# A change to a kernel

A Trainium2 kernel in raw Bass. Each change is traced through the code before it is run; then its result is given, and at the end why.

## The inputs

From the reference program:

~~~python
D_MODEL = 1024
BATCH = 1
SEQ = 1024
DEPTH = 1
CHUNK = 64
SSM_GROUP = 16
D_SSM = D_MODEL // 4
SSM_GROUPS = D_SSM // SSM_GROUP
SSM_STATE = 64
DT_MIN = 0.001
DT_MAX = 0.1
D_POOL = D_MODEL // 2
POOL_WINDOWS = (2, 4, 8, 16)
POOL_GROUPS = len(POOL_WINDOWS)
POOL_GC = D_POOL // POOL_GROUPS
POOL_MAX = max(POOL_WINDOWS)
D_IN = D_SSM + D_POOL + 2 * D_MODEL
N_EXPERT_GROUPS = 4
EXPERTS_PER_GROUP = 8
N_EXPERTS = N_EXPERT_GROUPS * EXPERTS_PER_GROUP
TOP_K_FINE = 2
D_EXPERT = D_MODEL // 2
N_MOD = 6
EPS = 1e-6
kernel_name = "hybrid_s5_pool_hiermoe_block"
~~~

The reference program's inputs, by name, type and shape:

~~~text
x: float32 [1, 1024, 1024]
c: float32 [1, 1024]
w_mod: float32 [1, 1024, 6144]
b_mod: float32 [1, 6144]
norm1_g: float32 [1, 1024]
w_in: float32 [1, 1024, 2816]
b_in: float32 [1, 2816]
ssm_lam_re: float32 [1, 16, 64]
ssm_lam_im: float32 [1, 16, 64]
ssm_log_dt: float32 [1, 16]
ssm_b_re: float32 [1, 16, 64, 16]
ssm_b_im: float32 [1, 16, 64, 16]
ssm_c_re: float32 [1, 16, 16, 64]
ssm_c_im: float32 [1, 16, 16, 64]
ssm_d: float32 [1, 256]
ssm_w_glu: float32 [1, 256, 256]
ssm_b_glu: float32 [1, 256]
pool_w: float32 [1, 4, 128, 128]
pool_scale: float32 [1, 512]
w_proj_ssm: float32 [1, 256, 1024]
w_proj_pool: float32 [1, 512, 1024]
w_out: float32 [1, 1024, 1024]
norm2_g: float32 [1, 1024]
router_coarse_w: float32 [1, 1024, 4]
router_coarse_b: float32 [1, 4]
router_fine_w: float32 [1, 1024, 32]
router_fine_b: float32 [1, 32]
moe_w_gate: float32 [1, 32, 1024, 512]
moe_w_up: float32 [1, 32, 1024, 512]
moe_w_down: float32 [1, 32, 512, 1024]
norm_f_g: float32 [1024]
~~~

## The kernel

This version passes the check below. Parts that the changes do not touch are left out, as marked.

~~~python
from contextlib import ExitStack
import numpy as np
import concourse.bass as bass
from concourse import mybir
ALU = mybir.AluOpType
ACT = mybir.ActivationFunctionType
AX = mybir.AxisListType
F32 = mybir.dt.float32
I32 = mybir.dt.int32
ds = bass.ds
P = 128
D = 1024
SEQ = 1024
J = SEQ // P
KD = D // P
HALF = 512
D_SSM, D_POOL = 256, 512
G, CH, ST = 16, 16, 64
WINDOWS = (2, 4, 8, 16)
NG, EPG = 4, 8
NE = NG * EPG
# ... lines 22 to 28 stand in the diff
V_BMOD, V_N1, V_N2, V_BIN, V_PSC, V_BGLU, V_C, V_ROWS = 0, 48, 56, 64, 86, 90, 92, 100
A_UT = 0
A_WRING = 8192
A_BT = 11264
# ... lines 33 to 41 left out
A_WOUT = A_POOL
A_ROUTE = A_WOUT + 8192
ARENA = A_SIN + 2048
def program(nc, a):
    ctx = ExitStack()
    sems = {}
    def sem(name):
        if name not in sems:
            sems[name] = ctx.enter_context(nc.semaphore(name))
        return sems[name]
    def sb(name, shape, dt=F32):
        return ctx.enter_context(nc.sbuf_tensor(name, shape, dt))
# ... lines 54 to 70 stand in the diff
        ypos = sb("ypos", [P, 2 * J], I32)
        def ar(off, n):
            return arena[:, off:off + n]
        h = H[:, :].rearrange("p (j d) -> p j d", j=J)
        uT = ar(A_UT, 8192).rearrange("p (k t) -> p k t", k=KD)
        wring = [ar(A_WRING + 1536 * s, 1536) for s in range(2)]
        wgate = [w[:, 0:1024].rearrange("p (k n) -> p k n", k=KD) for w in wring]
        wproj = [w[:, 1024:1536].rearrange("p (k n) -> p k n", k=4) for w in wring]
        bT = ar(A_BT, 4096).rearrange("p (g t) -> p g t", g=4)
        merged = ar(A_MERGED, 8192).rearrange("p (k t) -> p k t", k=KD)
        wsp = ar(A_WSP, 6144).rearrange("p (k n) -> p k n", k=KD)
        pool_buf = [ar(A_POOL + 1032 * i, 1032).rearrange("p (j c) -> p j c", j=J) for i in range(3)]
        cos_t = ar(A_COS, 2048).rearrange("p (g c) -> p g c", g=G)
        Xs = ar(A_COS, 2064).rearrange("p (g c) -> p g c", g=G)
        Tm = ar(A_T, 2048).rearrange("p (g n) -> p g n", g=G)
        CA = ar(A_CA, 2304).rearrange("p (g t h) -> p g t h", g=G, t=9)
        BPT = ar(A_BPT, 2048).rearrange("p (g n) -> p g n", g=G)
        yT = ar(A_BPT, 2048).rearrange("p (k t) -> p k t", k=2)
        sin_t = ar(A_SIN, 2048).rearrange("p (g c) -> p g c", g=G)
        zT = ar(A_SIN, 2048).rearrange("p (k t) -> p k t", k=2)
        modw = [ar(A_BT, 2048), ar(A_BT + 2048, 2048), ar(A_TMP, 2048)]
        modw = [m.rearrange("p (k n) -> p k n", k=KD) for m in modw]
        wout = ar(A_WOUT, 8192).rearrange("p (k n) -> p k n", k=KD)
        BP = ar(A_UT, 2048).rearrange("p (g n) -> p g n", g=G)
        ptmp = ar(A_UT + 2048, 2304)
        K0 = arena[0:CH, A_UT + 4352:A_UT + 8192].rearrange("p (g n) -> p g n", g=G)
        B_st, B_sw, C_st, C_sw = (work[:, 256 * i:256 * i + 256].rearrange("p (g h) -> p g h", g=G) for i in range(4))
        C_rows = work[:, 1024:1536].rearrange("p (s b n) -> p s b n", s=2, b=2)
        lam_rows = work[0:G, 1536:1792].rearrange("p (s n) -> p s n", s=2)
        pw_re = work[:, 1792:1936].rearrange("p (g t) -> p g t", g=G)
        pw_im = work[:, 1936:2080].rearrange("p (g t) -> p g t", g=G)
        Bb_st = work[:, 2080:2336].rearrange("p (g h) -> p g h", g=G)
        Bb_sw = work[:, 2336:2592].rearrange("p (g h) -> p g h", g=G)
        t16 = work[:, 2592:3456].rearrange("p (v g) -> p v g", g=G)
        vrows = ar(A_POOL, P)
        tab_tmp = ar(A_POOL + P, 1024).rearrange("p (g c) -> p g c", g=G)
# ... lines 107 to 111 left out
        SB = H[:, 6144:8192].rearrange("p (g c) -> p g c", g=G)
        Ysp = H[:, 4096:6144].rearrange("p (j g h) -> p j g h", j=J, g=G)
        gate1_bc, S2_bc, A2_bc = (work[:, 1024 * i:1024 * i + 1024] for i in range(3))
        slotw = [ar(12288 * s, 12288) for s in range(RING)]
# ... lines 116 to 133 stand in the diff
        ssq, rstd = small[:, 32:40], small[:, 40:48]
        half_neg = small[:, 48:49]
        phase_r8 = route[:, 0:16]
# ... lines 137 to 154 stand in the diff
        later = table(P)
        L = per_tile(NG + NE)
        rsc = table(8 * J).rearrange("p (v j) -> p v j", j=J)
        falling = table(EPG)
        g_hot, cdiff, cexp = per_tile(NG), per_tile(NG), per_tile(NG)
        fsel4 = per_tile(NE).rearrange("p j (i g) -> p j i g", g=NG)
        fsel, fdiff = per_tile(EPG), table(J)
        hot = [per_tile(EPG), per_tile(EPG)]
        wpick = table(2 * J).rearrange("p (k j) -> p k j", k=2)
        pick = [per_tile(NE), per_tile(NE)]
        M_all, M_before = table(J * NE), table(J * NE)
# ... lines 166 to 173 stand in the diff
        oh_hi = table(2 * J * MAX_TILES).rearrange("p (i s) -> p i s", s=MAX_TILES)
        wsave = small[:, 56:72].rearrange("p (k j) -> p k j", k=2)
        x_v = a["x"].rearrange("b (c j) d -> (b c) j d", j=J)
        out_v = a["out"].rearrange("b (c j) d -> (b c) j d", j=J)
        u2_v = u2_rows.rearrange("(c j) d -> c j d", j=J)
# ... lines 179 to 186 left out
        GP0 = D_SSM + D_POOL + D
# ... lines 188 to 190 left out
        def bcast(ap, n):
            return ap.rearrange("(o n) -> o n", o=1).to_broadcast([P, n]) if len(ap.shape) == 1 else ap.to_broadcast([P, n])
        wglu = sb("wglu", [P, 2 * D_SSM])[:, :].rearrange("p (k n) -> p k n", k=2)
        wpool = sb("wpool", [P, 4 * P])[:, :].rearrange("p (k n) -> p k n", k=4)
        NMOD1 = 2 * D // MODC
        NMOD = 6 * D // MODC
        FREE_NE = NE - RING
        def stand(eng, name):
            eng.sem_inc(sem("stood_" + name), 1)
        block = ctx.enter_context(nc.Block())
        @block.sync
        def _(sp):
            def load(dst, src, name):
                sp.dma_start(dst, src).then_inc(sem(name), 16)
            at = 0
            for name in ("b_mod", "norm1_g", "norm2_g", "b_in", "pool_scale", "ssm_b_glu", "c"):
                src = rows128(a[name])
                load(vrows[at:at + src.shape[0], :], src, "vrows_in")
                at += src.shape[0]
            for s, name in enumerate(("ssm_lam_re", "ssm_lam_im")):
                for half in range(2):
                    load(lam_rows[:, s, ST * half:ST * half + ST],
                         a[name].rearrange("l g p -> (l g) p"), "ssm_in")
            load(t16[:, 0, :], bcast(a["ssm_log_dt"], G), "ssm_in")
# ... lines 215 to 220 left out
            for q in range(4):
                load(h[:, 2 * q:2 * q + 2, :], x_v[:, 2 * q:2 * q + 2, :], f"x_in{q}")
            for i in range(NMOD1):
                if i >= RING:
                    sp.wait_ge(sem("modw_used"), i - RING + 1)
                load(modw[i % RING], wmod_v[:, :, MODC * i:MODC * i + MODC], f"modw_in{i % RING}")
            load(wsp[:, :, 0:D_SSM], win_v[:, :, 0:D_SSM], "wsp_in")
            load(wsp[:, :, D_SSM:768], win_v[:, :, D_SSM:768], "wsp_pool_in")
            load(d_bc, bcast(a["ssm_d"], D_SSM), "bias_in")
            load(bu_bc, bcast(a["b_in"][:, 0:D_SSM], D_SSM), "bias_in")
            for i in range(NMOD1, NMOD):
                sp.wait_ge(sem("modw_used"), i - RING + 1)
                load(modw[i % RING], wmod_v[:, :, MODC * i:MODC * i + MODC], f"modw_in{i % RING}")
            load(wglu, a["ssm_w_glu"].rearrange("l (k p) n -> p (l k) n", p=P), "wglu_in")
            load(wpool, a["pool_w"].rearrange("l g c d -> c (l g) d"), "wpool_in")
            load(rbias[:, 0:NG], bcast(a["router_coarse_b"], NG), "rbias_in")
            load(rbias[:, NG:NG + NE], bcast(a["router_fine_b"], NE), "rbias_in")
            def gate_weights(item, step2, s, wait):
                proj_v, nk, first = (wps_v, 2, GS0) if step2 else (wpp_v, 4, GP0)
                if wait is not None:
                    sp.wait_ge(sem("gate_mm"), wait)
                sp.dma_start(wgate[s], win_v[:, :, ds(item * 128 + (first - step2 * D), P)]).then_inc(sem(f"wring_in{s}"), 16)
                sp.dma_start(wproj[s][:, 0:nk, :], proj_v[:, :, ds(item * 128 - step2 * D, P)]).then_inc(sem(f"wproj_in{s}"), 16)
            for s in range(2):
                gate_weights(s, 0, s, None)
            with sp.Fori(1, KD // 2) as n:
                for s in range(2):
                    gate_weights(n * 2 + s, 0, s, n * 4 + (2 * s - 2))
            with sp.Fori(KD // 2, KD) as n:
                for s in range(2):
                    gate_weights(n * 2 + s, 1, s, n * 4 + (2 * s - 2))
            sp.wait_ge(sem("z_done"), 4)
            load(wout, wout_v, "wout_in")
            load(h, x_v, "x_again")
            load(u2t[0], bcast(a["norm2_g"], D), "n2_in")
            sp.wait_ge(sem("gate_mm"), 4 * KD)
            load(rw[:, :, 0:NG], a["router_coarse_w"].rearrange("l (k p) n -> p (l k) n", p=P), "rw_in")
            load(rw[:, :, NG:NG + NE], a["router_fine_w"].rearrange("l (k p) n -> p (l k) n", p=P), "rw_in")
            def load_expert(e, s):
                sp.dma_start(e_gate[s], eg_v[ds(e, 1)].rearrange("e p k n -> p (e k) n")).then_inc(sem(f"gateup_in{s}"), 16)
                sp.dma_start(e_up[s], eu_v[ds(e, 1)].rearrange("e p k n -> p (e k) n")).then_inc(sem(f"gateup_in{s}"), 16)
# ... lines 262 to 269 stand in the diff
            for s in range(2):
                sp.wait_ge(sem(f"u2_out{s}"), 16 * (J // 2))
            load_expert(2, 2)
            def next_expert(e, s):
                last = sp.value_load(tstart_i[0:1, ds(e - (RING - 1), 1)], min_val=1, max_val=MAX_TILES)
                sp.wait_ge(sem("tiles_done"), last)
                load_expert(e, s)
            with sp.Fori(1, NE // RING) as n:
                for s in range(RING):
# ... lines 279 to 284 stand in the diff
            def step(ins):
                own[0] += 1
                ins.then_inc(sem("pool_step"), 1)
                pool.wait_ge(sem("pool_step"), own[0])
            gp = nc.gpsimd
            gp.memset(ident[:, :], 0.0)
            gp.memset(ones[:, :], 1.0)
            gp.memset(half_neg, -0.5)
            gp.memset(nsgn, 1.0)
            step(gp.memset(sgn, -1.0))
            step(gp.memset(nsgn[ST:P, :], -1.0))
            step(gp.memset(sgn[ST:P, :], 1.0))
# ... lines 297 to 304 stand in the diff
                        allow_small_or_imprecise_dtypes=True)
            step(gp.memset(slot_tok[:, :], 0))
            for w in range(4):
                last = gp.tensor_scalar(pool_rcp[:, w], pool_rcp[:, w], float(WINDOWS[w]), None, ALU.min)
            last.then_inc(sem("consts_done"), 1)
            pool.wait_ge(sem("ms1_done"), 1)
            gp.tensor_tensor(rstd, rstd, half_neg.to_broadcast([P, J]), ALU.pow).then_inc(sem("rstd1_done"), 1)
            pool.wait_ge(sem("in_evac"), 12)
# ... lines 313 to 324 stand in the diff
                gp.tensor_tensor(rstd[:, j:j + 1], rstd[:, j:j + 1], half_neg, ALU.pow).then_inc(sem("rstd2_done"), 1)
            pool.wait_ge(sem("wout_done"), J)
            step(gp.memset(later, 1.0))
            gp.affine_select(out=later, in_=later, compare_op=ALU.is_gt, fill=0.0,
                             base=0, pattern=[[1, P]], channel_multiplier=-1).then_inc(sem("later_done"), 1)
            pool.wait_ge(sem("routed"), 1)
            for s in range(2):
                pool.wait_ge(sem(f"u2_out{s}"), 16 * (J // 2))
            gp.memset(idx_now[:, :], 0).then_inc(sem("x_rows_used"), 1)
# ... lines 334 to 344 stand in the diff
                    if t >= 2:
                        pool.wait_ge(sem("combined"), t - 1)
                    for k in range(2):
                        n = (2 * t + k) % 4
                        gp.indirect_dma_start(ycomb[n], None, y_rows, bass.IndirectOffsetOnAxis(
                            ap=ypos[:, J * k + t:J * k + t + 1], axis=0)).then_inc(sem(f"ycomb_in{n}"), 16)
                if t:
                    j = t - 1
                    pool.wait_ge(sem("ssq3_done"), j + 1)
                    step(gp.tensor_scalar(rstd[:, j:j + 1], ssq[:, j:j + 1], 1.0 / D, EPS, ALU.mult, ALU.add))
                    gp.tensor_tensor(rstd[:, j:j + 1], rstd[:, j:j + 1], half_neg, ALU.pow).then_inc(sem("rstd3_done"), 1)
        @block.tensor
        def _(pe):
            mm, tp = nc.tensor.matmul, nc.tensor.transpose
            def group(out, pairs):
                for i, (lhsT, rhs) in enumerate(pairs):
                    last = mm(out, lhsT, rhs, start=(i == 0), stop=(i == len(pairs) - 1))
                return last
            pe.wait_ge(sem("ident_done"), 1)
            pe.wait_ge(sem("vrows_in"), 16 * 7)
            tp(ps[:, 0, 0:V_ROWS], vrows[0:V_ROWS, :], ident[0:V_ROWS, 0:V_ROWS]).then_inc(sem("vec_mm"), 1)
            pe.wait_ge(sem("ssm_in"), 16 * 13)
            for s in range(2):
                tp(ps[:, 2, G * s:G * s + G], lam_rows[:, s, :], ident[0:G, 0:G])
            for s in range(2):
                for b in range(2):
                    last = tp(ps[:, 1, 256 * s + 128 * b:256 * s + 128 * b + 128], C_rows[:, s, b, :], ident[:, :])
            last.then_inc(sem("param_mm"), 1)
            def mod_columns(first, last_chunk, bank):
                for i in range(first, last_chunk):
                    pe.wait_ge(sem(f"modw_in{i % RING}"), 16 * (i // RING + 1))
                    for b in range(2):
                        last = group(ps[:, bank, 2 * i + b:2 * i + b + 1],
                                     [(modw[i % RING][:, k, 128 * b:128 * b + 128], csil[:, k:k + 1]) for k in range(KD)])
# ... lines 379 to 382 left out
            for g in range(G):
                last = mm(ps[0:CH, 2 + g // 4, 128 * (g % 4):128 * (g % 4) + 128], Bb_st[:, g, :], CA[:, g, 0:8, :],
# ... lines 385 to 406 left out
            def pool_project(gi):
# ... lines 408 to 410 left out
                for half in range(2):
                    group(ps[:, 4 + 2 * (gi % 2) + half, :],
                          [(wsp[:, k, col:col + 128], uT[:, k, HALF * half:HALF * half + HALF]) for k in range(KD)]).then_inc(sem("px_mm"), 1)
# ... lines 414 to 446 left out
            def gate_pair(n, step2):
                rhs, nk = (zT, 2) if step2 else (bT, 4)
                for s in range(2):
                    pe.wait_ge(sem(f"wring_in{s}"), n * 16 + 16 * (1 + 4 * step2))
                    pe.wait_ge(sem(f"wproj_in{s}"), n * 16 + 16 * (1 + 4 * step2))
                    for half in range(2):
# ... lines 453 to 456 left out
                        group(ps[:, 5 + 2 * half, :], [(wproj[s][:, k, :], rhs[:, k, cols]) for k in range(nk)]).then_inc(sem("proj_mm"), 1)
                        group(ps[:, 4 + 2 * half, :], [(wgate[s][:, k, :], uT[:, k, cols]) for k in range(KD)]).then_inc(sem("gate_mm"), 1)
# ... lines 459 to 470 left out
            for cb in range(2):
                for half in range(2):
                    for j in range(4):
                        last = tp(ps[:, 2 * cb + half, 128 * j:128 * j + 128],
                                  Ysp[:, 4 * half + j, 8 * cb:8 * cb + 8].rearrange("p g h -> p (g h)"), ident[:, :])
# ... lines 476 to 478 left out
            for ob in range(2):
                for half in range(2):
                    group(ps[:, 2 * ob + half, :], [(wglu[:, k, 128 * ob:128 * ob + 128], yT[:, k, HALF * half:HALF * half + HALF])
                                                   for k in range(2)]).then_inc(sem("glu_mm"), 1)
            pe.wait_ge(sem("z_done"), 4)
            with pe.Fori(0, KD // 2) as n:
                gate_pair(n, 1)
            pe.wait_ge(sem("mul_done"), 4 * KD + 2)
            for q in range(6):
                last = mm(ps[:, q, :], ones[:, :], work[:, HALF * q:HALF * q + HALF], start=True, stop=True)
# ... lines 489 to 492 left out
            for t in range(J + 2):
                if t < J:
                    if t >= 2:
                        pe.wait_ge(sem("h_psum_read"), 2 * (t - 1))
                    for half in range(2):
                        last = group(ps[:, 2 * (t % 2) + half, :],
                                     [(merged[:, k, 128 * t:128 * t + 128], wout[:, k, HALF * half:HALF * half + HALF]) for k in range(KD)])
                    last.then_inc(sem("wout_done"), 1)
                if 1 <= t <= J:
# ... lines 502 to 504 left out
                    for k in range(KD):
                        last = tp(ps[:, 4 + k // 4, 128 * (k % 4):128 * (k % 4) + 128], u2t[(t - 1) % 2][:, 128 * k:128 * k + 128], ident[:, :])
                    last.then_inc(sem("u2t_mm"), 1)
                if t >= 2:
                    j = t - 2
                    pe.wait_ge(sem("u2t_evac"), 2 * (j + 1))
                    group(ps[:, 6, (NG + NE) * j:(NG + NE) * (j + 1)],
                          [(u2T[j % 2][:, k, :], rw[:, k, :]) for k in range(KD)]).then_inc(sem("router_mm"), 1)
            pe.wait_ge(sem("picks_done"), 1)
# ... lines 514 to 570 stand in the diff
            act.wait_ge(sem("vec_done"), 1)
            fn(csil, vec[:, V_C:V_C + 8], ACT.Sigmoid).then_inc(sem("csig_done"), 1)
            for j in range(J):
# ... lines 574 to 576 left out
                fn(sg[:, :], h[:, j, :], ACT.Square, accum_out=ssq[:, j:j + 1]).then_inc(sem("ssq1_done"), 1)
            act.wait_ge(sem("k0_mm"), 1)
            act.wait_ge(sem("k0_zero"), 1)
            for q in range(4):
                fn(K0[:, 4 * q:4 * q + 4, 112:240], ps[0:CH, 2 + q, :].rearrange("p (g n) -> p g n", g=4), ACT.Copy).then_inc(sem("k0_evac"), 1)
# ... lines 582 to 585 left out
            for q in range(4):
                fn(BPT[:, 4 * q:4 * q + 4, :], ps[:, 2 + q, :].rearrange("p (g n) -> p g n", g=4), ACT.Copy).then_inc(sem("bpt_evac"), 1)
            act.wait_ge(sem("mod1_done"), 1)
            act.wait_ge(sem("t_in"), 16 * J)
            for half in range(2):
                for k in range(0, KD, 2):
                    n = KD * half + k
                    act.wait_ge(sem("ut_mm"), n + 1)
                    fn(uT[:, k, HALF * half:HALF * half + HALF], ps[:, n % 4, :], ACT.Identity,
                       scale=A1[:, k:k + 1], bias=S1[:, k:k + 1]).then_inc(sem("ut_act"), 1)
            def pool_in(gi):
# ... lines 597 to 600 left out
                for half in range(2):
                    act.wait_ge(sem("px_mm"), 2 * gi + half + 1)
                    fn(pool_buf[0][:, 4 * half:4 * half + 4, 1:P + 1],
                       ps[:, 4 + 2 * (gi % 2) + half, :].rearrange("p (j c) -> p j c", j=4), ACT.Identity,
                       bias=vec[:, V_BIN + 2 + 3 - gi:V_BIN + 3 + 3 - gi]).then_inc(sem("gate_bank_free"), 1)
            def pool_out(gi):
# ... lines 607 to 609 left out
                for half in range(2):
                    fn(bT[:, 3 - gi, HALF * half:HALF * half + HALF], ps[:, 2 * (gi % 2) + half, :], ACT.Copy,
                       scale=vec[:, V_PSC + 3 - gi:V_PSC + 4 - gi]).then_inc(sem("bt_evac"), 1)
            pool_in(0)
            for q in range(4):
                act.wait_ge(sem("v_mm"), q + 1)
                fn(V[:, 4 * q:4 * q + 4, :], ps[:, q, :].rearrange("p (g n) -> p g n", g=4), ACT.Copy).then_inc(sem("v_evac"), 1)
            pool_in(1)
            for q in range(4):
# ... lines 619 to 621 left out
                fn(SA[:, dst, :], src, ACT.Copy).then_inc(sem("in_evac"), 1)
                fn(SB[0:ST, dst, :], src[ST:P], ACT.Copy).then_inc(sem("in_evac"), 1)
                fn(SB[ST:P, dst, :], src[0:ST], ACT.Copy).then_inc(sem("in_evac"), 1)
# ... lines 625 to 629 left out
            def gate_pair(n, step2):
                for s in range(2):
                    for half in range(2):
                        it = n * 4 + (2 * s + half + 16 * step2)
                        act.wait_ge(sem("gate_mm"), it + 1)
                        act.wait_ge(sem("mul_done"), it + 1)
                        stand(act, "act")
# ... lines 637 to 645 stand in the diff
            act.wait_ge(sem("y_evac"), 1)
            fn(gtmp, Y_flat, ACT.Square).then_inc(sem("ysq_done"), 1)
            act.wait_ge(sem("gelu_arg"), 1)
            fn(gtmp, gtmp, ACT.Sigmoid, scale=2.0 * (2.0 / np.pi) ** 0.5).then_inc(sem("gelu_sig"), 1)
            gate_pair(3, 0)
            for cb in range(2):
                for half in range(2):
                    act.wait_ge(sem("yt_mm"), 2 * cb + half + 1)
                    fn(yT[:, cb, HALF * half:HALF * half + HALF], ps[:, 2 * cb + half, :], ACT.Copy).then_inc(sem("yt_evac"), 1)
            for ob in range(2):
                for half in range(2):
# ... lines 657 to 660 left out
                    fn(sg[:, HALF * half:HALF * half + HALF], ps[:, 2 * ob + half, :], ACT.Sigmoid,
                       bias=vec[:, V_BGLU + ob:V_BGLU + ob + 1]).then_inc(sem("glu_sig"), 1)
            act.wait_ge(sem("z_done"), 4)
            with act.Fori(0, KD // 2) as n:
                gate_pair(n, 1)
            def second_norm(j):
# ... lines 667 to 669 left out
                fn(sg[:, :], h[:, j, :], ACT.Square, accum_out=ssq[:, j:j + 1]).then_inc(sem("ssq2_done"), 1)
            def rows_out(j):
# ... lines 672 to 676 left out
                for b in range(2):
                    fn(u2T[j % 2][:, 4 * b:4 * b + 4, :], ps[:, 4 + b, :].rearrange("p (k t) -> p k t", k=4), ACT.Copy).then_inc(sem("u2t_evac"), 1)
# ... lines 679 to 684 left out
            fn(cexp, cdiff, ACT.Exp).then_inc(sem("coarse_exp"), 1)
            act.wait_ge(sem("fine_diff"), 1)
            fn(wpick[:, 0, :], fdiff, ACT.Sigmoid, scale=-1.0)
# ... lines 688 to 708 stand in the diff
                if j:
                    act.wait_ge(sem("ssq3_done"), j)
                fn(sg[:, :], h[:, j, :], ACT.Square, accum_out=ssq[:, j:j + 1]).then_inc(sem("ssq3_done"), 1)
# ... lines 712 to 718 left out
        def _(dve):
            v = nc.vector
            own = [0]
            def step(ins):
                own[0] += 1
                ins.then_inc(sem("dve_step"), 1)
                dve.wait_ge(sem("dve_step"), own[0])
            def tt(out, in0, in1, op):
                return v.tensor_tensor(out, in0, in1, op)
            def bc(ap, axis, n):
                ap = ap.unsqueeze(axis)
                shape = list(ap.shape)
                shape[axis] = n
                return ap.to_broadcast(shape)
# ... lines 733 to 741 left out
            v.tensor_copy(work[:, 512:1024], ps[:, 1, :])
# ... lines 743 to 878 left out
            for q in range(4):
                dve.wait_ge(sem("u_mm"), 2 * q + 2)
                tt(U[:, :, 2 * q:2 * q + 2, :].rearrange("p g j h -> p j g h"),
                   ps[:, q, :].rearrange("p (j g h) -> p j g h", j=2, g=G),
                   bc(bu_bc.rearrange("p (g h) -> p g h", g=G), 1, 2), ALU.add).then_inc(sem("u_evac"), 1)
# ... lines 884 to 886 left out
            tt(gate2, ps[:, 7, 40:48], vec[:, V_BMOD + 40:V_BMOD + 48], ALU.add).then_inc(sem("mod2_done"), 1)
# ... lines 888 to 914 left out
            v.memset(small[:, 51:52], 0.0).then_inc(sem("mul_done"), 2)
# ... lines 916 to 955 left out
            for ob in range(2):
                for half in range(2):
                    dve.wait_ge(sem("glu_sig"), 2 * ob + half + 1)
                    cols = slice(HALF * half, HALF * half + HALF)
                    tt(zT[:, ob, cols], yT[:, ob, cols], sg[:, cols], ALU.mult).then_inc(sem("z_done"), 1)
            with dve.Fori(0, KD // 2) as n:
# ... lines 962 to 964 left out
            v.tensor_copy(work[:, 0:2048], ps[:, 0:4, :].rearrange("p b n -> p (b n)"))
            v.scalar_tensor_tensor(A2_bc, ps[:, 4:6, :].rearrange("p b n -> p (b n)"), 1.0, u2t[0], ALU.add, ALU.mult)
            step(v.memset(small[:, 51:52], 0.0))
            v.memset(small[:, 51:52], 0.0).then_inc(sem("mod_rows_done"), 1)
            dve.wait_ge(sem("x_again"), 16)
            hs = [0]
            for t in range(J + 1):
                if t < J:
# ... lines 973 to 976 left out
                    for half in range(2):
                        cols = slice(HALF * half, HALF * half + HALF)
# ... lines 979 to 988 left out
            step(tt(L, ps[:, 6, 0:J * (NG + NE)].rearrange("p (j n) -> p j n", j=J), bc(rbias, 1, J), ALU.add))
            coarse, fine = L[:, :, 0:NG], L[:, :, NG:NG + NE].rearrange("p j (g i) -> p j g i", g=NG)
            m1, m2, mc, csum, t8 = (rsc[:, i, :] for i in range(5))
            def first_best(out, val, n, best, scratch):
                step(v.tensor_reduce(best, val, AX.X, ALU.max))
                step(tt(out, val, bc(best, 2, n), ALU.is_equal))
# ... lines 995 to 1001 stand in the diff
            step(v.tensor_reduce(fsel, fsel4, AX.X, ALU.add))
            first_best(hot[0], fsel, EPG, m1, t8)
            step(v.scalar_tensor_tensor(fsel, hot[0], -3.0e38, fsel, ALU.mult, ALU.add))
# ... lines 1005 to 1010 left out
            step(tt(wpick, wpick, bc(csum, 1, 2), ALU.mult))
            for k in range(2):
                step(tt(pick[k].rearrange("p j (g i) -> p j g i", g=NG), bc(g_hot, 3, EPG), bc(hot[k], 2, NG), ALU.mult))
            step(tt(M3, pick[0], pick[1], ALU.add))
            step(v.memset(Mb3[:, 0, :], 0.0))
# ... lines 1016 to 1024 stand in the diff
            step(v.tensor_tensor_scan(tstart[:, 1:NE + 1], ones[:, 0:NE], ntile, 0.0, ALU.mult, ALU.add))
            step(v.tensor_copy(tstart_i[:, :], tstart))
            for k in range(2):
                step(tt(Mp3, rank, pick[k], ALU.mult))
# ... lines 1029 to 1071 stand in the diff
                    for k in range(2):
                        n = (2 * t + k) % 4
                        dve.wait_ge(sem(f"ycomb_in{n}"), 16 * (t // 2 + 1))
                        ins = v.scalar_tensor_tensor(h[:, t, :], ycomb[n], wsave[:, k, t:t + 1], h[:, t, :], ALU.mult, ALU.add)
# ... lines 1076 to 1079 left out
                if t:
                    j = t - 1
                    dve.wait_ge(sem("rstd3_done"), j + 1)
                    v.scalar_tensor_tensor(h[:, j, :], h[:, j, :], rstd[:, j:j + 1], gf_bc[:, :], ALU.mult, ALU.mult).then_inc(sem("out_done"), 1)
_OUTS = [((1, SEQ, D), "float32")]
def kernel(**inputs):
# ... lines 1086 to 1091 left out
    for name, value in inputs.items():
        value = _np.ascontiguousarray(value)
        arrays[f"in_{name}_dram"] = value
        args[name] = nc.dram_tensor(f"in_{name}_dram", value.shape, _mybir.dt.from_np(value.dtype), kind="ExternalInput").ap()
    for shape, dtype in _OUTS:
        args["out"] = nc.dram_tensor("out_0_dram", shape, _mybir.dt.from_np(_np.dtype(dtype)), kind="ExternalOutput").ap()
# ... lines 1098 to 1100 left out
~~~

## The check

Each version is built for the chip and then run in the instruction-level simulator with its race detector on. The run must end, and the outputs must be finite and agree with the reference within bounds. A version can fail by a data race, a semaphore race, a deadlock, NaN or inf, wrong values, a read of memory that it has not written, or a refusal by the build. The simulator fills memory that was never written with NaN and refuses most reads of bytes that still belong to an earlier tile.

## Change 1, to the kernel above

~~~diff
--- before.py
+++ after.py
@@ -22,7 +22,7 @@
 DE = 512
 KE = DE // P
 EPS = 1e-6
-TS = 64
+TS = 128
 MAX_TILES = 2 * SEQ // TS + NE
 RING = 3
 MODC = 256
@@ -54,17 +54,17 @@
     with ctx:
         ps = ctx.enter_context(nc.psum_tensor("ps", [P, 8, HALF], F32))
         u2_rows = nc.dram_tensor("u2_rows", [SEQ, D], F32, kind="Internal").ap()
-        y_rows = nc.dram_tensor("y_rows", [(MAX_TILES + 1) * TS, D], F32, kind="Internal").ap()
+        y_rows = nc.dram_tensor("y_rows", [MAX_TILES * TS, D], F32, kind="Internal").ap()
         H = sb("H", [P, J * D])
         arena = sb("arena", [P, ARENA])
         work = sb("work", [P, 3456])
-        gf_bc = sb("gf_bc", [P, D])
+        gate2_bc = sb("gate2_bc", [P, D])
         ident = sb("ident", [P, P])
         ones = sb("ones", [P, P])
         vec = sb("vec", [P, V_ROWS])
         small = sb("small", [P, 96])
         bias_bc = sb("bias_bc", [P, 512])
-        route = sb("route", [P, 208])
+        route = sb("route", [P, 196])
         tstart_i = sb("tstart_i", [P, NE + 1], I32)
         slot_tok = sb("slot_tok", [P, MAX_TILES + 1], I32)
         idx_now = sb("idx_now", [P, 1], I32)
@@ -116,18 +116,16 @@
         e_gate = [w[:, 0:4096].rearrange("p (k n) -> p k n", k=KD) for w in slotw]
         e_up = [w[:, 4096:8192].rearrange("p (k n) -> p k n", k=KD) for w in slotw]
         e_down = [w[:, 8192:12288].rearrange("p (k n) -> p k n", k=KE) for w in slotw]
-        x_tile = work[0:TS, 0:1024]
-        y_tile = work[0:TS, 1024:2048]
-        xT = work[:, 2048:2560].rearrange("p (k t) -> p k t", k=KD)
-        yTe = work[:, 2560:3072].rearrange("p (k t) -> p k t", k=KD)
-        silu_b = work[:, 3072:3200].rearrange("p (b t) -> p b t", b=2)
-        actT = work[:, 3200:3456].rearrange("p (f t) -> p f t", f=KE)
+        x_tile, y_tile = work[:, 0:1024], work[:, 1024:2048]
+        xT = work[:, 2048:3072].rearrange("p (k t) -> p k t", k=KD)
+        gate2_diag = y_tile
         u2t = [ar(A_ROUTE + 1024 * i, 1024) for i in range(2)]
         u2T = [ar(A_ROUTE + 2048 + 1024 * i, 1024).rearrange("p (k t) -> p k t", k=KD) for i in range(2)]
         ROUTERW = KD * (NG + NE)
         rw = ar(A_ROUTE + 4096, ROUTERW).rearrange("p (k n) -> p k n", k=KD)
         assert A_ROUTE + 4096 + ROUTERW <= ARENA
-        aux = ar(24576, 6144)
+        AUX = A_ROUTE - 24576
+        aux = ar(24576, AUX)
         csil = small[:, 0:8]
         A1, S1 = small[:, 8:16], small[:, 16:24]
         gate2 = small[:, 24:32]
@@ -137,18 +135,21 @@
         sgn = small[:, 49:50]
         nsgn = small[:, 50:51]
         pool_rcp = route[:, 16:80].rearrange("p (w j c) -> p w j c", w=4, j=J)
-        iota64 = route[:, 80:144]
-        m64 = route[:, 144:160]
-        tokid = route[:, 160:168]
-        rbias = route[:, 168:204]
+        iota = route[:, 16:16 + TS]
+        tokid = route[:, 144:152]
+        rbias = route[:, 152:188]
+        whole = route[:, 188:196]
         sg = sb("sg", [P, 2 * HALF])
+        hidden = sg[:, 0:DE]
+        hiddenT = sg[:, DE:2 * DE].rearrange("p (f t) -> p f t", f=KE)
         ycomb = [ar(1024 * i, 1024) for i in range(4)]
+        gf_bc = ar(12288 * 2, D)
         gtmp, Y_flat = H[:, 6144:8192], H[:, 4096:6144]
         m_buf = [1, 2, 1, 2]
         aux_at = [0]
         def table(n):
             aux_at[0] += n
-            assert aux_at[0] <= 6144
+            assert aux_at[0] <= AUX
             return aux[:, aux_at[0] - n:aux_at[0]]
         def per_tile(n):
             return table(J * n).rearrange("p (j n) -> p j n", j=J)
@@ -166,8 +167,8 @@
         M3, Mb3 = (m.rearrange("p (j e) -> p j e", j=J) for m in (M_all, M_before))
         Mp3 = per_tile(NE)
         M_total, ntile, tstart = table(NE), table(NE), table(NE + 1)
-        cmp_t = table(16 * NE).rearrange("p (e m) -> p e m", m=16)
-        cmp_r = table(15 * 2 * J).rearrange("p (e m) -> p e m", m=15)
+        cmp_t = table(8 * NE).rearrange("p (e m) -> p e m", m=8)
+        cmp_r = table(7 * 2 * J).rearrange("p (e m) -> p e m", m=7)
         fl = table(2 * J)
         rk, hi = (table(2 * J).rearrange("p (k j) -> p k j", k=2) for _ in range(2))
         oh_lo = table(2 * J * TS).rearrange("p (i s) -> p i s", s=TS)
@@ -262,8 +263,6 @@
                 sp.dma_start(e_down[s], ed_v[ds(e, 1)].rearrange("e p k n -> p (e k) n")).then_inc(sem(f"down_in{s}"), 16)
             load_expert(0, 0)
             sp.wait_ge(sem("mod_rows_done"), 1)
-            sp.wait_ge(sem("y_rows_out"), 16)
-            load(gf_bc[:, :], bcast(a["norm_f_g"], D), "gf_in")
             sp.wait_ge(sem("wout_done"), J)
             load_expert(1, 1)
             sp.wait_ge(sem("routed"), 1)
@@ -279,6 +278,9 @@
                     next_expert(n * RING + s, s)
             for e in range(NE // RING * RING, NE):
                 next_expert(e, e % RING)
+            last = sp.value_load(tstart_i[0:1, NE - 2:NE - 1], min_val=1, max_val=MAX_TILES)
+            sp.wait_ge(sem("tiles_done"), last)
+            load(gf_bc, bcast(a["norm_f_g"], D), "gf_in")
         @block.gpsimd
         def _(pool):
             own = [0]
@@ -297,8 +299,7 @@
             gp.affine_select(out=ident[:, :], in_=ident[:, :], compare_op=ALU.not_equal, fill=1.0,
                              base=0, pattern=[[-1, P]], channel_multiplier=1).then_inc(sem("ident_done"), 1)
             gp.memset(K0, 0.0).then_inc(sem("k0_zero"), 1)
-            gp.iota(iota64, [[1, TS]], base=0, channel_multiplier=0, allow_small_or_imprecise_dtypes=True)
-            gp.iota(m64, [[TS, 16]], base=0, channel_multiplier=0, allow_small_or_imprecise_dtypes=True)
+            gp.iota(whole, [[TS, 8]], base=0, channel_multiplier=0, allow_small_or_imprecise_dtypes=True)
             gp.iota(tokid, [[1, J]], base=0, channel_multiplier=J, allow_small_or_imprecise_dtypes=True)
             for w in range(4):
                 gp.iota(pool_rcp[:, w], [[1, J], [J, 2]], base=1, channel_multiplier=0,
@@ -313,12 +314,13 @@
             gp.tensor_tensor(SA, SA, cos_t, ALU.mult)
             step(gp.tensor_tensor(SB, SB, sin_t, ALU.mult))
             gp.tensor_tensor(SA, SA, SB, ALU.subtract).then_inc(sem("turned"), 1)
-            gp.memset(gf_bc[:, :], 0.0).then_inc(sem("zeros_ready"), 1)
+            gp.memset(gate2_bc[:, :], 0.0).then_inc(sem("zeros_ready"), 1)
             pool.wait_ge(sem("z_swapped"), 2)
             step(gp.tensor_tensor(SB, SB, cos_t, ALU.mult))
             step(gp.tensor_tensor(SA, SA, sin_t, ALU.mult))
             step(gp.memset(Xs[:, :, 0:1], 0.0))
             gp.tensor_tensor(Xs[:, :, 1:P + 1], SB, SA, ALU.add).then_inc(sem("state_done"), 1)
+            gp.iota(iota, [[1, TS]], base=0, channel_multiplier=0, allow_small_or_imprecise_dtypes=True)
             for j in range(J):
                 pool.wait_ge(sem("ssq2_done"), j + 1)
                 step(gp.tensor_scalar(rstd[:, j:j + 1], ssq[:, j:j + 1], 1.0 / D, EPS, ALU.mult, ALU.add))
@@ -334,11 +336,11 @@
             n_tiles = pool.value_load(tstart_i[0:1, NE:NE + 1], min_val=NE, max_val=MAX_TILES)
             with pool.Fori(0, n_tiles + 1) as g:
                 pool.wait_ge(sem("x_rows_used"), g + 1)
-                gp.tensor_copy(idx_now[0:TS, :], slot_tok[0:TS, ds(g, 1)]).then_inc(sem("idx_ready"), 1)
+                gp.tensor_copy(idx_now[:, :], slot_tok[:, ds(g, 1)]).then_inc(sem("idx_ready"), 1)
                 pool.wait_ge(sem("idx_ready"), g + 1)
                 stand(pool, "pool")
-                gp.indirect_dma_start(x_tile, None, u2_rows, bass.IndirectOffsetOnAxis(ap=idx_now[0:TS, 0:1], axis=0)).then_inc(sem("x_rows_in"), 16)
-            pool.wait_ge(sem("y_rows_out"), n_tiles * 16 + 32)
+                gp.indirect_dma_start(x_tile, None, u2_rows, bass.IndirectOffsetOnAxis(ap=idx_now[:, 0:1], axis=0)).then_inc(sem("x_rows_in"), 16)
+            pool.wait_ge(sem("y_rows_out"), n_tiles * 16 + 16)
             stand(pool, "pool")
             for t in range(J + 1):
                 if t < J:
@@ -514,57 +516,75 @@
             pe.wait_ge(sem("later_done"), 1)
             group(ps[:, 7, 0:J * NE], [(later, M_all), (ones[:, :], M_before)])
             mm(ps[:, 7, J * NE:J * NE + NE], ones[:, :], M_total, start=True, stop=True).then_inc(sem("rank_mm"), 1)
+            pe.wait_ge(sem("gate2_diag_done"), 1)
+            for q in range(2):
+                last = mm(ps[:, 4 + q, :], ones[:, :], gate2_diag[:, HALF * q:HALF * q + HALF], start=True, stop=True)
+            last.then_inc(sem("gate2_mm"), 1)
             pe.wait_ge(sem("onehots_done"), 1)
-            group(ps[0:TS, 0, 0:MAX_TILES], [(oh_lo[:, i, :], oh_hi[:, i, :]) for i in range(2 * J)]).then_inc(sem("slot_mm"), 1)
+            group(ps[:, 0, 0:MAX_TILES], [(oh_lo[:, i, :], oh_hi[:, i, :]) for i in range(2 * J)]).then_inc(sem("slot_mm"), 1)
+            def gate(g, s):
+                pe.wait_ge(sem("xt_ready"), g * 2 + 2)
+                group(ps[:, 0, :], [(xT[:, k, :], e_gate[s][:, k, :]) for k in range(KD)]).then_inc(sem("gate_done"), 1)
+            def up(s):
+                group(ps[:, 1, :], [(xT[:, k, :], e_up[s][:, k, :]) for k in range(KD)]).then_inc(sem("up_done"), 1)
             def transpose_x(g1):
                 pe.wait_ge(sem("x_rows_in"), g1 * 16)
+                for k in range(KD):
+                    last = tp(ps[:, 4 + k // 4, 128 * (k % 4):128 * (k % 4) + 128], x_tile[:, 128 * k:128 * k + 128], ident[:, :])
+                last.then_inc(sem("x_rows_used"), 1)
+            def transpose_hidden(g):
+                pe.wait_ge(sem("hidden_ready"), g)
+                for f in range(KE):
+                    last = tp(ps[:, 6, 128 * f:128 * f + 128], hidden[:, 128 * f:128 * f + 128], ident[:, :])
+                last.then_inc(sem("hidden_used"), 1)
+            def down(g, s):
+                pe.wait_ge(sem("hiddent_ready"), g)
+                pe.wait_ge(sem("y_copied"), g)
+                for half in range(2):
+                    last = group(ps[:, 2 + half, :], [(hiddenT[:, f, :], e_down[s][:, f, HALF * half:HALF * half + HALF]) for f in range(KE)])
+                last.then_inc(sem("tiles_done"), 1)
+            def tile(g, s, s_before):
+                transpose_hidden(g)
+                gate(g, s)
+                up(s)
+                transpose_x(g + 2)
+                down(g, s_before)
+            def expert(e, s, n):
+                t0 = pe.value_load(tstart_i[0:1, ds(e, 1)], min_val=1, max_val=MAX_TILES)
+                t1 = pe.value_load(tstart_i[0:1, ds(e + 1, 1)], min_val=1, max_val=MAX_TILES)
+                transpose_hidden(t0)
+                pe.wait_ge(sem(f"gateup_in{s}"), n * 32 + 32)
                 stand(pe, "pe")
-                for k in range(KD):
-                    last = tp(ps[:, 3, TS * k:TS * k + TS], x_tile[:, 128 * k:128 * k + 128], ident[0:TS, 0:TS])
-                last.then_inc(sem("x_rows_used"), 1)
-            def transpose_y(g):
-                pe.wait_ge(sem("yt_ready"), g + 1)
-                stand(pe, "pe")
-                for k in range(KD):
-                    last = tp(ps[0:TS, 4 + k // 4, 128 * (k % 4):128 * (k % 4) + 128], yTe[:, k, :], ident[:, :])
-                last.then_inc(sem("y_mm2"), 1)
-            def expert(e, s, n):
-                t0 = pe.value_load(tstart_i[0:1, ds(e, 1)], min_val=0, max_val=MAX_TILES)
-                t1 = pe.value_load(tstart_i[0:1, ds(e + 1, 1)], min_val=1, max_val=MAX_TILES)
-                pe.wait_ge(sem(f"gateup_in{s}"), n * 32 + 32)
+                gate(t0, s)
+                up(s)
+                transpose_x(t0 + 2)
+                down(t0, (s - 1) % RING)
                 pe.wait_ge(sem(f"down_in{s}"), n * 16 + 16)
                 stand(pe, "pe")
-                with pe.Fori(t0, t1) as g:
-                    pe.wait_ge(sem("xt_ready"), g + 1)
-                    def gate_up(f):
-                        for w, at in ((e_gate[s], 0), (e_up[s], TS)):
-                            last = group(ps[:, f % 2, at:at + TS], [(w[:, k, 128 * f:128 * f + 128], xT[:, k, :]) for k in range(KD)])
-                        last.then_inc(sem("gu_mm"), 1)
-                    def down(f):
-                        pe.wait_ge(sem("act_ready"), g * KE + (f + 1))
-                        for b in range(KD):
-                            last = mm(ps[:, 2, TS * b:TS * b + TS], e_down[s][:, f, 128 * b:128 * b + 128], actT[:, f, :],
-                                      start=(f == 0 and b == 0), stop=(f == KE - 1), skip_group_check=True)
-                        return last
-                    gate_up(0)
-                    transpose_y(g)
-                    gate_up(1)
-                    down(0)
-                    gate_up(2)
-                    down(1)
-                    gate_up(3)
-                    down(2)
-                    transpose_x(g + 2)
-                    down(3).then_inc(sem("tiles_done"), 1)
+                with pe.If(t1 > t0 + 1):
+                    with pe.Fori(t0 + 1, t1) as g:
+                        tile(g, s, s)
             pe.wait_ge(sem("routed"), 1)
             n_tiles = pe.value_load(tstart_i[0:1, NE:NE + 1], min_val=NE, max_val=MAX_TILES)
+            t1 = pe.value_load(tstart_i[0:1, 1:2], min_val=1, max_val=MAX_TILES)
+            pe.wait_ge(sem("gate2_rows"), 1)
             transpose_x(1)
-            with pe.Fori(0, NE // RING) as n:
-                for s in range(RING):
-                    expert(n * RING + s, s, n)
-            for e in range(NE // RING * RING, NE):
-                expert(e, e % RING, NE // RING)
-            transpose_y(n_tiles)
+            pe.wait_ge(sem("gateup_in0"), 32)
+            gate(0, 0)
+            up(0)
+            transpose_x(2)
+            pe.wait_ge(sem("down_in0"), 16)
+            with pe.If(t1 > 1):
+                with pe.Fori(1, t1) as g:
+                    tile(g, 0, 0)
+            with pe.Fori(0, (NE - 1) // RING) as n:
+                expert(n * RING + 1, 1, n)
+                expert(n * RING + 2, 2, n)
+                expert(n * RING + 3, 0, n + 1)
+            for e in range((NE - 1) // RING * RING + 1, NE):
+                expert(e, e % RING, e // RING)
+            transpose_hidden(n_tiles)
+            down(n_tiles, (NE - 1) % RING)
         @block.scalar
         def _(act):
             fn = nc.scalar.activation
@@ -637,9 +657,9 @@
                         col = V_BIN + (6 if step2 else 14) + s
                         fn(sg[:, HALF * half:HALF * half + HALF], ps[:, 4 + 2 * half, :], ACT.Sigmoid,
                            bias=vec[:, ds(n * 2 + col, 1)] if not isinstance(n, int) else vec[:, n * 2 + col:n * 2 + col + 1]).then_inc(sem("gate_bank_free"), 1)
-            spare = y_rows[(NE + 1) * TS:, :].rearrange("(r p) d -> p r d", p=P)
+            spare = y_rows[NE * TS:, :].rearrange("(r p) d -> p r d", p=P)
             act.wait_ge(sem("zeros_ready"), 1)
-            act.dma_start(spare, gf_bc[:, :].unsqueeze(1).to_broadcast([P, spare.shape[1], D])).then_inc(sem("y_rows_out"), 16)
+            act.dma_start(spare, gate2_bc[:, :].unsqueeze(1).to_broadcast([P, spare.shape[1], D])).then_inc(sem("y_rows_out"), 16)
             with act.Fori(0, 2) as n:
                 gate_pair(n, 0)
             gate_pair(2, 0)
@@ -688,21 +708,22 @@
             fn(wpick[:, 1, :], fdiff, ACT.Sigmoid).then_inc(sem("fine_sig"), 1)
             act.wait_ge(sem("routed"), 1)
             n_tiles = act.value_load(tstart_i[0:1, NE:NE + 1], min_val=NE, max_val=MAX_TILES)
+            def silu(g):
+                act.wait_ge(sem("gate_done"), g + 1)
+                fn(hidden, ps[:, 0, :], ACT.Silu).then_inc(sem("silu_done"), 1)
+            def take_x(g1):
+                act.wait_ge(sem("x_rows_used"), g1 + 1)
+                fn(xT[:, 0:4, :], ps[:, 4, :].rearrange("p (k t) -> p k t", k=4), ACT.Copy).then_inc(sem("xt_ready"), 1)
             def rows_to_dram(g):
-                act.wait_ge(sem("y_mm2"), g + 1)
-                act.wait_ge(sem("y_rows_out"), g * 16 + 16)
-                fn(y_tile[:, 0:HALF], ps[0:TS, 4, :], ACT.Copy).then_inc(sem("y_copy_act"), 1)
-                act.wait_ge(sem("y_copy_act"), g + 1)
-                act.wait_ge(sem("y_copy_dve"), g + 1)
-                act.dma_start(y_rows[ds(g * TS, TS), :], y_tile).then_inc(sem("y_rows_out"), 16)
-            with act.Fori(0, n_tiles) as g:
-                for f in range(KE):
-                    act.wait_ge(sem("gu_mm"), g * KE + (f + 1))
-                    if f >= 2:
-                        act.wait_ge(sem("act_ready"), g * KE + (f - 1))
-                    fn(silu_b[:, f % 2, :], ps[:, f % 2, 0:TS], ACT.Silu).then_inc(sem("silu_done"), 1)
-                    if f == 0:
-                        rows_to_dram(g)
+                act.wait_ge(sem("y_copied"), g + 1)
+                act.dma_start(y_rows[ds((g - 1) * TS, TS), :], y_tile).then_inc(sem("y_rows_out"), 16)
+            take_x(1)
+            silu(0)
+            take_x(2)
+            with act.Fori(1, n_tiles) as g:
+                silu(g)
+                take_x(g + 2)
+                rows_to_dram(g)
             rows_to_dram(n_tiles)
             for j in range(J):
                 act.wait_ge(sem("combined"), j + 1)
@@ -995,7 +1016,7 @@
                 step(tt(out, out, bc(falling[:, 0:n], 1, J), ALU.mult))
                 step(v.tensor_reduce(scratch, out, AX.X, ALU.max))
                 step(tt(out, out, bc(scratch, 2, n), ALU.is_equal))
-            step(v.tensor_scalar(falling, iota64[:, 0:8], -1.0, 9.0, ALU.mult, ALU.add))
+            step(v.tensor_scalar(falling, iota[:, 0:8], -1.0, 9.0, ALU.mult, ALU.add))
             first_best(g_hot, coarse, NG, mc, t8)
             tt(cdiff, coarse, bc(mc, 2, NG), ALU.subtract).then_inc(sem("coarse_diff"), 1)
             step(tt(fsel4, fine.rearrange("p j g i -> p j i g"), bc(g_hot, 2, EPG), ALU.mult))
@@ -1016,9 +1037,12 @@
             for j in range(1, J):
                 step(tt(Mb3[:, j, :], Mb3[:, j - 1, :], M3[:, j - 1, :], ALU.add))
             tt(M_total, Mb3[:, J - 1, :], M3[:, J - 1, :], ALU.add).then_inc(sem("picks_done"), 1)
+            for b in range(KD):
+                last = v.tensor_scalar(gate2_diag[:, 128 * b:128 * b + 128], ident[:, :], gate2[:, b:b + 1], None, ALU.mult)
+            last.then_inc(sem("gate2_diag_done"), 1)
             dve.wait_ge(sem("rank_mm"), 1)
             rank = ps[:, 7, 0:J * NE].rearrange("p (j e) -> p j e", j=J)
-            step(tt(cmp_t, bc(ps[:, 7, J * NE:J * NE + NE], 2, 16), bc(m64, 1, NE), ALU.is_gt))
+            step(tt(cmp_t, bc(ps[:, 7, J * NE:J * NE + NE], 2, 8), bc(whole, 1, NE), ALU.is_gt))
             step(v.tensor_reduce(ntile, cmp_t, AX.X, ALU.add))
             step(v.tensor_scalar(ntile, ntile, 1.0, None, ALU.max))
             step(v.memset(tstart[:, 0:1], 0.0))
@@ -1029,43 +1053,53 @@
                 step(v.tensor_reduce(rk[:, k, :], Mp3, AX.X, ALU.add))
                 step(tt(Mp3, bc(tstart[:, 0:NE], 1, J), pick[k], ALU.mult))
                 step(v.tensor_reduce(hi[:, k, :], Mp3, AX.X, ALU.add))
-            step(tt(cmp_r, bc(rk.rearrange("p k j -> p (k j)"), 2, 15), bc(m64[:, 1:16], 1, 2 * J), ALU.is_ge))
+            step(tt(cmp_r, bc(rk.rearrange("p k j -> p (k j)"), 2, 7), bc(whole[:, 1:8], 1, 2 * J), ALU.is_ge))
             step(v.tensor_reduce(fl, cmp_r, AX.X, ALU.add))
             hi_f, rk_f = hi.rearrange("p k j -> p (k j)"), rk.rearrange("p k j -> p (k j)")
             step(tt(hi_f, hi_f, fl, ALU.add))
             step(v.scalar_tensor_tensor(rk_f, fl, -float(TS), rk_f, ALU.mult, ALU.add))
-            step(tt(oh_lo, bc(iota64, 1, 2 * J), bc(rk_f, 2, TS), ALU.is_equal))
-            step(tt(oh_hi, bc(iota64, 1, 2 * J), bc(hi_f, 2, MAX_TILES), ALU.is_equal))
+            step(tt(oh_lo, bc(iota, 1, 2 * J), bc(rk_f, 2, TS), ALU.is_equal))
+            step(tt(oh_hi, bc(iota[:, 0:MAX_TILES], 1, 2 * J), bc(hi_f, 2, MAX_TILES), ALU.is_equal))
             for k in range(2):
                 last = tt(oh_hi[:, J * k:J * k + J, :], oh_hi[:, J * k:J * k + J, :], bc(tokid, 2, MAX_TILES), ALU.mult)
             last.then_inc(sem("onehots_done"), 1)
-            step(v.tensor_scalar(fl, hi_f, float(TS), float(TS), ALU.mult, ALU.add))
+            step(v.tensor_scalar(fl, hi_f, float(TS), None, ALU.mult))
             step(tt(fl, fl, rk_f, ALU.add))
             step(v.tensor_copy(ypos[:, :], fl))
             step(v.tensor_copy(wsave, wpick))
-            v.memset(yTe, 0.0).then_inc(sem("yt_ready"), 1)
             dve.wait_ge(sem("slot_mm"), 1)
-            v.tensor_copy(slot_tok[0:TS, 0:MAX_TILES], ps[0:TS, 0, 0:MAX_TILES]).then_inc(sem("routed"), 1)
+            v.tensor_copy(slot_tok[:, 0:MAX_TILES], ps[:, 0, 0:MAX_TILES]).then_inc(sem("routed"), 1)
             dve.wait_ge(sem("routed"), 1)
             n_tiles = dve.value_load(tstart_i[0:1, NE:NE + 1], min_val=NE, max_val=MAX_TILES)
             def take_x(g1):
                 dve.wait_ge(sem("x_rows_used"), g1 + 1)
-                v.tensor_copy(xT, ps[:, 3, :].rearrange("p (k t) -> p k t", k=KD)).then_inc(sem("xt_ready"), 1)
-            def copy_rows(g):
-                dve.wait_ge(sem("y_mm2"), g + 1)
-                dve.wait_ge(sem("y_rows_out"), g * 16 + 16)
-                v.tensor_copy(y_tile[:, HALF:D], ps[0:TS, 5, :]).then_inc(sem("y_copy_dve"), 1)
+                v.tensor_copy(xT[:, 4:8, :], ps[:, 5, :].rearrange("p (k t) -> p k t", k=4)).then_inc(sem("xt_ready"), 1)
+            def times_up(g):
+                dve.wait_ge(sem("silu_done"), g + 1)
+                dve.wait_ge(sem("up_done"), g + 1)
+                tt(hidden, hidden, ps[:, 1, :], ALU.mult).then_inc(sem("hidden_ready"), 1)
+            def take_hidden(g):
+                dve.wait_ge(sem("hidden_used"), g)
+                v.tensor_copy(hiddenT, ps[:, 6, :].rearrange("p (f t) -> p f t", f=KE)).then_inc(sem("hiddent_ready"), 1)
+            def take_y(g):
+                dve.wait_ge(sem("tiles_done"), g)
+                dve.wait_ge(sem("y_rows_out"), g * 16)
+                tt(y_tile, ps[:, 2:4, :].rearrange("p b n -> p (b n)"), gate2_bc[:, :], ALU.mult).then_inc(sem("y_copied"), 1)
+            dve.wait_ge(sem("gate2_mm"), 1)
+            dve.wait_ge(sem("y_rows_out"), 16)
+            v.tensor_copy(gate2_bc[:, :], ps[:, 4:6, :].rearrange("p b n -> p (b n)")).then_inc(sem("gate2_rows"), 1)
+            dve.wait_ge(sem("gate2_rows"), 1)
+            v.memset(small[:, 51:52], 0.0).then_inc(sem("y_copied"), 1)
             take_x(1)
-            with dve.Fori(0, n_tiles) as g:
-                for f in range(KE):
-                    dve.wait_ge(sem("silu_done"), g * KE + (f + 1))
-                    tt(actT[:, f, :], silu_b[:, f % 2, :], ps[:, f % 2, TS:2 * TS], ALU.mult).then_inc(sem("act_ready"), 1)
-                    if f == 0:
-                        copy_rows(g)
+            times_up(0)
+            take_x(2)
+            with dve.Fori(1, n_tiles) as g:
+                take_hidden(g)
+                times_up(g)
                 take_x(g + 2)
-                dve.wait_ge(sem("tiles_done"), g + 1)
-                tt(yTe, ps[:, 2, :].rearrange("p (k t) -> p k t", k=KD), bc(gate2, 2, TS), ALU.mult).then_inc(sem("yt_ready"), 1)
-            copy_rows(n_tiles)
+                take_y(g)
+            take_hidden(n_tiles)
+            take_y(n_tiles)
             dve.wait_ge(sem("gf_in"), 16)
             for t in range(J + 1):
                 if t < J:
~~~

### Trace

1. Hunks in diff order.
- TS 64→128, so MAX_TILES = 2048/128+32 = 48.
- y_rows loses its leading pad tile. `gate2_bc` takes `gf_bc`'s 4 KiB. route shrinks 208→196.
- x_tile, y_tile and xT are re-cut in work. gate2_diag aliases y_tile. AUX becomes A_ROUTE-24576.
- iota sits on route 16:144, over pool_rcp 16:80; whole, tokid and rbias move. hidden and hiddenT sit in sg, gf_bc in ring slot 2.
- cmp_t has 8 thresholds, cmp_r 7.
- SP: gf load moves to the end behind tiles_done. Pool: later iota, full idx_now, y_rows_out threshold.
- PE: gate2 broadcast in banks 4,5; a loop skewed by one tile over banks 0 to 6. ACT and DVE are rewritten to match. DVE also changes the routing tables and ypos.

2. Space. SBUF tensors only shrink: route by 48 B, slot_tok by 64 B, gf_bc swapped for equal size. Aux tables: 128+288+64+8+96+256+64+8+128+16+512+512+256+97 = 2433; then cmp_t 256, cmp_r 112, fl 16, rk/hi 32, oh_lo 2048, oh_hi 768 give 5665. AUX depends on A_POOL, which is left out. Its buffers laid end to end (pool 3096, cos 2064, T 2048, CA 2304, BPT 2048, sin 2048) after merged and tmp suggest A_POOL 23552, A_ROUTE 31744 and AUX 7168. The assert should hold, though the constant is not printed.

3. Routing arithmetic. Two distinct experts per token, so an expert holds at most 1024 rows, or 8 tiles; `whole` = 0..896 compared with is_gt gives the ceiling. Ranks reach 1023; thresholds 128..896 give a quotient up to 7. Tiles are at most 16+32 = 48; slot_tok has 49 columns, and Pool's last trip reads column n_tiles ≤ 48, zeroed earlier. iota[:,0:48] covers hi ≤ 47. These agree.

4. y_rows indices. ypos = 128·tile + rank with no extra TS. rows_to_dram(g) writes at (g-1)·128, for tile g-1, g = 1..n_tiles. spare = rows 4096..6143, 16 blocks of 128. Consistent.

5. Is route free under iota? whole 188:196, tokid 144:152 and rbias 152:188 clear both pool_rcp and iota. The iota write comes after `state_done` on Pool, itself behind `z_swapped` ≥ 2. The DVE reads of pool_rcp and the z_swapped increments are in left-out lines. The early consts use `whole`, so nothing needs iota early. Whether all four windows are averaged before z_swapped cannot be closed here; it stays a risk. The first printed DVE read of iota, for `falling`, comes after the router matmuls, which depend on rstd2_done, which Pool issues after iota. That side is ordered.

6. gate2 broadcast. DVE writes diag into work 1024:2048, formerly S2_bc; the printed setup and rewrite of that area are DVE's, and the second-norm rows feeding the routing precede it. Block b holds ident·gate2[:,b]; ones.T @ diag gives column 128b+p = gate2[p,b] on every row. Banks 4,5 were emptied, since PE waited `u2t_evac` up to 16 before the last router group. DVE copies after gate2_mm and `y_rows_out` ≥ 16, so the spare DMA has finished reading the zeros. The PE waits gate2_rows before transpose_x(1). DVE issues diag before its rank_mm wait, so no cycle arises.

7. x path. Memset gives x_rows_used 1; gather 0 goes, x_rows_in 16, transpose_x(1) → used 2, and both take_x(1) pass. xt_ready = 2, gate(0) needs 2. transpose_x(2) follows up(0), so take_x(2) cannot overwrite xT early. Middle g=10: gate(10) needs 22; could ACT alone supply a count? ACT's take_x(12) needs transpose_x(12), which follows gate(10). So 22 means 11 from each engine. Last g = n_tiles-1: transpose_x(n_tiles+1) matches the n_tiles+1 gathers. Banks 4,5 are rewritten only after that xt_ready.

8. hidden. transpose_hidden(1) needs hidden_ready 1 = times_up(0), which waited silu_done 1 and up_done 1. gate(1) then rewrites bank 0 and up(1) bank 1, both read already. silu(1) needs gate_done 2, and the Trainium skill's TensorE page says matmuls complete in program order, so the transposes have finished with hidden. Bank 6: transpose_hidden(g+1) needs hidden_ready g+1, whose DVE op follows take_hidden(g) on a strict FIFO. hiddenT: take_hidden(g+1) needs hidden_used g+1, behind down(g).

9. y path. y_copied starts at 1 from the memset. down(1) needs hiddent_ready 1 and y_copied 1 → tiles_done 1; take_y(1) needs tiles_done 1 and y_rows_out 16 → y_copied 2; ACT stores → 32. down(2) needs y_copied 2; take_y(2) needs 32, so y_tile is free. At the end down(n_tiles), take_y(n_tiles), store, total 16+16·n_tiles, exactly Pool's wait.

10. Deadlock across engines? PE at trip g waits DVE's take_hidden(g), which needs only hidden_used g, already issued. DVE's take_y(g) waits down(g), which needs take_y(g-1). ACT's rows_to_dram(g) waits take_y(g). The next silu waits for nothing that ACT is holding. No cycle.

11. Experts. Fori(0,10) covers 1..30, tail e=31 with slot 1 and n=10: gateup_in1 ≥ 352 = 11 loads (1,4,..,31). expert(3,0,1) needs 64. At a transition down(t0,(s-1)%3) uses the old slot, before which down_in was awaited. next_expert(e) waits tiles_done ≥ tstart[e-2], meaning the last down of e-3 is done, and its gate and up earlier. Expert e+1 is loaded behind the end of e-2, so nobody starves. A one-tile expert skips the inner Fori by `pe.If(t1 > t0 + 1)`.

12. gf_bc at 24576 is slot 2, last held by expert 29. `tstart_i[NE-2]` = tstart[30] = end of 29, including its down. DVE waits gf_in. ycomb in slot 0 is filled after all y stores. sg is overwritten by ACT's Square after combined, behind y_copied of the last tile.

13. Legality and removed parts. take_y reads one PSUM operand over two banks plus SBUF; times_up likewise has one PSUM input. All PSUM writes are fp32, and each group fits a bank. The removed yt_ready, act_ready, gu_mm and y_copy semaphores have no printed waiters left. Some `stand` calls are gone; single and double waits without one also occur in printed passing parts, but what `stand` guards is not shown.

14. Weighing. The loop counts, banks and ring slots all close. Riskiest new access: iota over pool_rcp, resting on `pool.wait_ge(sem("z_swapped"), 2)` and unseen DVE order; a data race there would be the first failure. Next is the unprinted AUX. The forecast is a pass.

Verdict before the run: it passes the check (chance of passing: 77 in 100).

### Result

The version passed the check.

## Why change 1 passed

A near version failed with a data race:

~~~text
PsumBankConflict: PSUM bank conflict (core 0): PE WRITE(ps) and the earlier DVE READ(ps) both use PSUM bank 4, partitions 0-31, and nothing orders them: the earlier instruction is DVE instruction #513 and engine PE is only synchronized with DVE instructions through #512.
Prior Instruction I-4171 : DVE TensorCopy wait:S[y_rows_out]>=16 out=[dt.float32@gate2_bc_set:[[1024, 128], [1, 1024]]] in=[dt.float32@ps_set+2048:[[4096, 128], [1, 1024]]]  update:S[gate2_rows]++1
[cut]
~~~

From that version to this one:

~~~diff
--- before.py
+++ after.py
@@ -568,4 +568,5 @@
             n_tiles = pe.value_load(tstart_i[0:1, NE:NE + 1], min_val=NE, max_val=MAX_TILES)
             t1 = pe.value_load(tstart_i[0:1, 1:2], min_val=1, max_val=MAX_TILES)
+            pe.wait_ge(sem("gate2_rows"), 1)
             transpose_x(1)
             pe.wait_ge(sem("gateup_in0"), 32)
~~~

Banks 4 and 5 change use. PE first puts the broadcast gate there with `mm(ps[:, 4 + q, :], ones[:, :], gate2_diag[...]`. DVE copies it out with `v.tensor_copy(gate2_bc[:, :], ps[:, 4:6, :]...)`, and `transpose_x(1)` then writes x into the same banks.

The line that keeps this right is `pe.wait_ge(sem("gate2_rows"), 1)`, directly before `transpose_x(1)`. Its increment rides on the copy itself, so PE writes only after the read is complete. It cannot cycle: the copy needs `gate2_mm`, issued earlier by PE, and `y_rows_out` at 16, from the early spare store.

Without that line, PE has only `routed` (raised by the DVE copy into `slot_tok`) and `x_rows_in`, which rests on Pool and the gather. The gate copy comes after `routed` on DVE, so neither covers it. The message says this: DVE #513 is the copy that updates `gate2_rows`, reading `ps_set+2048`, which is 4 × 512, bank 4; PE is synchronized only through #512, likely the `slot_tok` copy.

The message gives the rule: a PE write and a DVE read of one bank and quadrant must be ordered. The PSUM page of the Trainium skill agrees, and says that such a pair raises `PSUM_COLLISION` if it meets. Neither version is shown run on a chip.

The trace in hindsight. Step 6 decided it: "The PE waits gate2_rows before transpose_x(1)", beside the copy that waits on `gate2_mm` and `y_rows_out`. It did not say that `routed` alone would leave the copy uncovered, and step 14 ranked the iota over `pool_rcp` as riskiest instead.



Step 2 guessed `A_POOL` and AUX; the pass settles that the assert holds, not that AUX is 7168. Step 5 rested on left-out DVE lines; the race detector reported nothing on iota over `pool_rcp`. Step 6 also leaned on left-out lines for earlier users of `work` and banks 4 and 5. Step 13 left open what `stand` guards; the run passed without the removed calls, which does not explain them.

To carry over. When a change gives a PSUM bank a one-time use before a loop that refills it, check that the engine refilling it is ordered after the last read, as by a wait on the semaphore of that read or of a later compute instruction of the reading engine, not only after an earlier increment from the same reading engine.
